# Weight-prefetch distances kept per trip, and the ScalarE schedule of the first block's up-projection phase rearranged

A Trainium2 kernel in raw Bass, reviewed for correctness before it was run.

## The reference

~~~python
import jax, jax.numpy as jnp
from jax import lax
import numpy as np
import math
D_MODEL = 2048
BATCH = 1
SEQ = 256
DEPTH = 1
PLE_DIM = 256
MIX_WIDTH = D_MODEL
HG_KEY = 128
HG_VAL = 128
HG_WIDTH = MIX_WIDTH // 2
HG_HEADS = HG_WIDTH // HG_KEY
ATT_HEAD_DIM = 128
ATT_WIDTH = MIX_WIDTH - HG_WIDTH
ATT_HEADS = ATT_WIDTH // ATT_HEAD_DIM
DILATED_BRANCHES = ((128, 1), (512, 4), (2048, 16))
ATT_BLOCK = 128
CHUNK = 64
D_FF = 5632
CONV_WIDTH = 3
EPS = 1e-6
IN_SIZES = (HG_WIDTH, HG_WIDTH, HG_WIDTH, HG_WIDTH, ATT_WIDTH, ATT_WIDTH, ATT_WIDTH)
IN_COLS = sum(IN_SIZES)
def rms_norm(x, w):
    x32 = x.astype(jnp.float32)
    y = x32 * lax.rsqrt(jnp.mean(x32 * x32, axis=-1, keepdims=True) + EPS)
    return (y * w.astype(jnp.float32)).astype(x.dtype)
def hgrn2_mixer(q_raw, f_raw, i_raw, g_raw, lb, norm_w):
    B, S, _ = q_raw.shape
    f32 = jnp.float32
    q = jax.nn.silu(q_raw.astype(f32)).reshape(B, S, HG_HEADS, HG_KEY)
    lbh = lb.astype(f32).reshape(HG_HEADS, HG_KEY)
    f = lbh + (1.0 - lbh) * jax.nn.sigmoid(f_raw.astype(f32).reshape(B, S, HG_HEADS, HG_KEY))
    k = 1.0 - f
    logf = jnp.log(f)
    v = i_raw.astype(f32).reshape(B, S, HG_HEADS, HG_VAL)
    n_chunks = S // CHUNK
    def to_chunks(t):
        return t.reshape(B, n_chunks, CHUNK, HG_HEADS, t.shape[-1]).transpose(1, 0, 3, 2, 4)
    qc, kc, vc = to_chunks(q), to_chunks(k), to_chunks(v)
    bc = jnp.cumsum(to_chunks(logf), axis=3)
    causal = jnp.tril(jnp.ones((CHUNK, CHUNK), dtype=bool))
    def step(state, xs):
        qt, kt, vt, bt = xs
        inter = jnp.einsum('bhck,bhkv->bhcv', qt * jnp.exp(bt), state)
        rel = bt[:, :, :, None, :] - bt[:, :, None, :, :]
        decay = jnp.exp(jnp.where(causal[:, :, None], rel, -jnp.inf))
        scores = jnp.einsum('bhtk,bhsk,bhtsk->bhts', qt, kt, decay)
        intra = jnp.einsum('bhts,bhsv->bhtv', scores, vt)
        b_last = bt[:, :, -1, :]
        new_state = jnp.exp(b_last)[..., None] * state + jnp.einsum(
            'bhsk,bhsv->bhkv', kt * jnp.exp(b_last[:, :, None, :] - bt), vt)
        return new_state, inter + intra
    s0 = jnp.zeros((B, HG_HEADS, HG_KEY, HG_VAL), f32)
    _, oc = lax.scan(step, s0, (qc, kc, vc, bc))
    o = oc.transpose(1, 0, 3, 2, 4).reshape(B, S, HG_HEADS, HG_VAL)
    o = o * lax.rsqrt(jnp.mean(o * o, axis=-1, keepdims=True) + EPS)
    o = o.reshape(B, S, HG_WIDTH) * norm_w.astype(f32) * jax.nn.silu(g_raw.astype(f32))
    return o.astype(q_raw.dtype)
def dilated_branch(q, k, v, window, dilation):
    B, Sp, H, E = q.shape
    span = window // dilation
    nb = Sp // dilation // ATT_BLOCK
    def to_blocks(t):
        return t.reshape(B, nb, ATT_BLOCK, dilation, H, E).transpose(0, 3, 4, 1, 2, 5)
    def with_prev(t):
        prev = jnp.pad(t[:, :, :, :-1], ((0, 0), (0, 0), (0, 0), (1, 0), (0, 0), (0, 0)))
        return jnp.concatenate([prev, t], axis=4)
    qb = to_blocks(q)
    kw, vw = with_prev(to_blocks(k)), with_prev(to_blocks(v))
    s = jnp.einsum('brhnqe,brhnke->brhnqk', qb, kw) * (E ** -0.5)
    qi = jnp.arange(ATT_BLOCK)[:, None]
    kj = jnp.arange(2 * ATT_BLOCK)[None, :]
    dist = ATT_BLOCK + qi - kj
    blk = jnp.arange(nb)[:, None, None]
    valid = (dist >= 0) & (dist <= span) & ((blk > 0) | (kj >= ATT_BLOCK)[None])
    s = jnp.where(valid, s, -jnp.inf)
    lse = jax.nn.logsumexp(s, axis=-1)
    o = jnp.einsum('brhnqk,brhnke->brhnqe', jnp.exp(s - lse[..., None]), vw)
    o = o.transpose(0, 3, 4, 1, 2, 5).reshape(B, Sp, H, E)
    lse = lse.transpose(0, 3, 4, 1, 2).reshape(B, Sp, H)
    return o, lse
def dilated_attention_mixer(q_raw, k_raw, v_raw):
    B, S, _ = q_raw.shape
    unit = ATT_BLOCK * max(d for _, d in DILATED_BRANCHES)
    Sp = -(-S // unit) * unit
    def prep(t):
        t = t.astype(jnp.float32).reshape(B, S, ATT_HEADS, ATT_HEAD_DIM)
        return jnp.pad(t, ((0, 0), (0, Sp - S), (0, 0), (0, 0)))
    q, k, v = prep(q_raw), prep(k_raw), prep(v_raw)
    branches = [dilated_branch(q, k, v, w, d) for w, d in DILATED_BRANCHES]
    outs = jnp.stack([o for o, _ in branches])
    lses = jnp.stack([l for _, l in branches])
    wts = jax.nn.softmax(lses, axis=0)
    o = jnp.einsum('nbsh,nbshe->bshe', wts, outs)[:, :S]
    return o.reshape(B, S, ATT_WIDTH).astype(q_raw.dtype)
def conv_gated_mlp(u, w_up, conv_w, conv_b, w_down):
    S = u.shape[1]
    up = u @ w_up
    pad = jnp.pad(up, ((0, 0), (CONV_WIDTH - 1, 0), (0, 0)))
    up = conv_b + sum(pad[:, j:j + S] * conv_w[j] for j in range(CONV_WIDTH))
    gate, val = jnp.split(up, 2, axis=-1)
    return (jax.nn.gelu(gate, approximate=True) * val) @ w_down
def first_inputs(seed: int = 0) -> dict:
    key = jax.random.key(seed)
    ks = jax.random.split(key, 20)
    f32 = jnp.float32
    def nrm(k, shape, scale):
        return jax.random.normal(k, shape, f32) * scale
    def gain(k, shape):
        return 1.0 + 0.05 * jax.random.normal(k, shape, f32)
    L = DEPTH
    return {
        'x': nrm(ks[0], (BATCH, SEQ, D_MODEL), 1.0),
        'p': nrm(ks[1], (DEPTH, BATCH, SEQ, PLE_DIM), 1.0),
        'ln_mix_pre': gain(ks[2], (L, D_MODEL)),
        'w_in': nrm(ks[3], (L, D_MODEL, IN_COLS), D_MODEL ** -0.5),
        'lb_logits': nrm(ks[4], (L, HG_WIDTH), 0.1),
        'hgrn_norm': gain(ks[5], (L, HG_WIDTH)),
        'w_out': nrm(ks[6], (L, MIX_WIDTH, D_MODEL), MIX_WIDTH ** -0.5),
        'ln_mix_post': gain(ks[7], (L, D_MODEL)),
        'ln_ffn_pre': gain(ks[8], (L, D_MODEL)),
        'w_up': nrm(ks[9], (L, D_MODEL, 2 * D_FF), D_MODEL ** -0.5),
        'conv_w': nrm(ks[10], (L, CONV_WIDTH, 2 * D_FF), CONV_WIDTH ** -0.5),
        'conv_b': nrm(ks[11], (L, 2 * D_FF), 0.02),
        'w_down': nrm(ks[12], (L, D_FF, D_MODEL), D_FF ** -0.5),
        'ln_ffn_post': gain(ks[13], (L, D_MODEL)),
        'w_pe': nrm(ks[14], (L, PLE_DIM, D_MODEL), PLE_DIM ** -0.5),
        'w_pg': nrm(ks[15], (L, D_MODEL, D_MODEL), D_MODEL ** -0.5),
    }
def first_block(x, p, ln_mix_pre, w_in, lb_logits, hgrn_norm, w_out, ln_mix_post,
              ln_ffn_pre, w_up, conv_w, conv_b, w_down, ln_ffn_post, w_pe, w_pg):
    lb_all = jnp.cumsum(jax.nn.softmax(lb_logits.astype(jnp.float32), axis=0), axis=0)
    lb_all = lb_all - lb_all[0]
    split_at = [int(c) for c in np.cumsum(IN_SIZES)[:-1]]
    h = x
    for l in range(DEPTH):
        u = rms_norm(h, ln_mix_pre[l])
        hq, hf, hi, hg, aq, ak, av = jnp.split(u @ w_in[l], split_at, axis=-1)
        o_rec = hgrn2_mixer(hq, hf, hi, hg, lb_all[l], hgrn_norm[l])
        o_att = dilated_attention_mixer(aq, ak, av)
        mixed = jnp.concatenate([o_rec, o_att], axis=-1) @ w_out[l]
        h = h + rms_norm(mixed, ln_mix_post[l])
        y = conv_gated_mlp(rms_norm(h, ln_ffn_pre[l]), w_up[l], conv_w[l], conv_b[l], w_down[l])
        h = h + rms_norm(y, ln_ffn_post[l])
        h = h + (p[l] @ w_pe[l]) * jax.nn.sigmoid(h @ w_pg[l])
    return h
Q_BLOCK = 128
MIX_WIDTH_2 = D_MODEL
DIFF_HEADS = 4
DIFF_QK_DIM = 128
DIFF_V_DIM = 2 * DIFF_QK_DIM
DIFF_WIDTH = DIFF_HEADS * DIFF_V_DIM
GMLP_CHUNK = 128
GMLP_GROUPS = 8
GMLP_GROUP_DIM = 128
GMLP_WIDTH = GMLP_GROUPS * GMLP_GROUP_DIM
IN_DIM = 3 * DIFF_HEADS * 2 * DIFF_QK_DIM // 2 * 2 // 2 * 1 + 0
IN_DIM = 2 * (DIFF_HEADS * 2 * DIFF_QK_DIM) + DIFF_WIDTH + 2 * GMLP_WIDTH
NUM_BUCKETS = 32
MAX_DISTANCE = 128
FFN_HIDDEN = ((8 * D_MODEL // 3 + 255) // 256) * 256
NEG_INF = -1e30
def rms_norm_2(x, g):
    x32 = x.astype(jnp.float32)
    y = x32 * lax.rsqrt(jnp.mean(x32 * x32, axis=-1, keepdims=True) + EPS)
    return (y * g.astype(jnp.float32)).astype(x.dtype)
def layer_norm(x, g, b):
    x32 = x.astype(jnp.float32)
    mu = jnp.mean(x32, axis=-1, keepdims=True)
    xc = x32 - mu
    y = xc * lax.rsqrt(jnp.mean(xc * xc, axis=-1, keepdims=True) + EPS)
    return (y * g.astype(jnp.float32) + b.astype(jnp.float32)).astype(x.dtype)
def t5_bucket(rel):
    half = NUM_BUCKETS // 2
    max_exact = half // 2
    ret = jnp.where(rel > 0, half, 0)
    n = jnp.abs(rel)
    nf = jnp.maximum(n, 1).astype(jnp.float32)
    large = max_exact + (jnp.log(nf / max_exact) / math.log(MAX_DISTANCE / max_exact)
                         * (half - max_exact)).astype(jnp.int32)
    large = jnp.minimum(large, half - 1)
    return ret + jnp.where(n < max_exact, n, large)
def diff_attention(q, k, v, lam, rel_bias):
    seq = q.shape[1]
    scale = DIFF_QK_DIM ** -0.5
    outs = []
    for blk in range(seq // Q_BLOCK):
        q0, q1 = blk * Q_BLOCK, (blk + 1) * Q_BLOCK
        qb, kb, vb = q[:, q0:q1], k[:, :q1], v[:, :q1]
        qpos = jnp.arange(q0, q1, dtype=jnp.int32)
        kpos = jnp.arange(q1, dtype=jnp.int32)
        logits = jnp.einsum('bqhmd,bkhmd->bhmqk', qb, kb).astype(jnp.float32) * scale
        bias = rel_bias[t5_bucket(kpos[None, :] - qpos[:, None])]
        bias = jnp.transpose(bias, (2, 0, 1)).astype(jnp.float32)
        mask = (kpos[None, :] // CHUNK) <= (qpos[:, None] // CHUNK)
        logits = jnp.where(mask, logits + bias[None, :, None], NEG_INF)
        probs = jax.nn.softmax(logits, axis=-1)
        attn = probs[:, :, 0] - lam * probs[:, :, 1]
        outs.append(jnp.einsum('bhqk,bkhe->bqhe', attn.astype(v.dtype), vb))
    return jnp.concatenate(outs, axis=1)
def gmlp_spatial_gate(u, vg, ln_g, ln_b, ws, bs):
    bsz, seq, _ = u.shape
    nb = seq // GMLP_CHUNK
    vn = layer_norm(vg, ln_g, ln_b).reshape(bsz, nb, GMLP_CHUNK, GMLP_GROUPS, GMLP_GROUP_DIM)
    pos = jnp.arange(GMLP_CHUNK)
    mask = (pos[None, :] // CHUNK) <= (pos[:, None] // CHUNK)
    ws_m = jnp.where(mask[None], ws, jnp.zeros_like(ws))
    s = jnp.einsum('gij,bnjgc->bnigc', ws_m, vn) + jnp.transpose(bs)[None, None, :, :, None]
    out = u.reshape(bsz, nb, GMLP_CHUNK, GMLP_GROUPS, GMLP_GROUP_DIM) * s
    return out.reshape(bsz, seq, GMLP_WIDTH)
def second_inputs(seed: int = 0) -> dict:
    key = jax.random.key(seed)
    ks = jax.random.split(key, 24)
    f32 = jnp.float32
    nrm = lambda k, shape, s: jax.random.normal(k, shape, f32) * s
    gain = lambda k, shape: 1.0 + 0.05 * jax.random.normal(k, shape, f32)
    return {
        "x": jax.random.normal(ks[0], (BATCH, SEQ, D_MODEL), f32),
        "p": jax.random.normal(ks[1], (DEPTH, BATCH, SEQ, PLE_DIM), f32),
        "w_in": nrm(ks[2], (DEPTH, D_MODEL, IN_DIM), D_MODEL ** -0.5),
        "w_out": nrm(ks[3], (DEPTH, MIX_WIDTH_2, D_MODEL), MIX_WIDTH_2 ** -0.5),
        "attn_norm_g": gain(ks[4], (DEPTH, D_MODEL)),
        "ffn_norm_g": gain(ks[5], (DEPTH, D_MODEL)),
        "final_norm_g": gain(ks[6], (D_MODEL,)),
        "lambda_q1": nrm(ks[7], (DEPTH, DIFF_QK_DIM), 0.1),
        "lambda_k1": nrm(ks[8], (DEPTH, DIFF_QK_DIM), 0.1),
        "lambda_q2": nrm(ks[9], (DEPTH, DIFF_QK_DIM), 0.1),
        "lambda_k2": nrm(ks[10], (DEPTH, DIFF_QK_DIM), 0.1),
        "subln_g": gain(ks[11], (DEPTH, DIFF_V_DIM)),
        "rel_bias": nrm(ks[12], (NUM_BUCKETS, DIFF_HEADS), 0.2),
        "gmlp_ln_g": gain(ks[13], (DEPTH, GMLP_WIDTH)),
        "gmlp_ln_b": nrm(ks[14], (DEPTH, GMLP_WIDTH), 0.02),
        "gmlp_ws": nrm(ks[15], (DEPTH, GMLP_GROUPS, GMLP_CHUNK, GMLP_CHUNK), GMLP_CHUNK ** -0.5),
        "gmlp_b": gain(ks[16], (DEPTH, GMLP_GROUPS, GMLP_CHUNK)),
        "ffn_w1": nrm(ks[17], (DEPTH, D_MODEL, FFN_HIDDEN), D_MODEL ** -0.5),
        "ffn_w3": nrm(ks[18], (DEPTH, D_MODEL, FFN_HIDDEN), D_MODEL ** -0.5),
        "ffn_w2": nrm(ks[19], (DEPTH, FFN_HIDDEN, D_MODEL), FFN_HIDDEN ** -0.5),
        "pl_w_up": nrm(ks[20], (DEPTH, PLE_DIM, D_MODEL), PLE_DIM ** -0.5),
        "pl_w_gate": nrm(ks[21], (DEPTH, D_MODEL, D_MODEL), D_MODEL ** -0.5),
    }
def second_block(x, p, w_in, w_out, attn_norm_g, ffn_norm_g, final_norm_g,
              lambda_q1, lambda_k1, lambda_q2, lambda_k2, subln_g, rel_bias,
              gmlp_ln_g, gmlp_ln_b, gmlp_ws, gmlp_b, ffn_w1, ffn_w3, ffn_w2,
              pl_w_up, pl_w_gate):
    bsz, seq, _ = x.shape
    qk_cols = DIFF_HEADS * 2 * DIFF_QK_DIM
    splits = [qk_cols, 2 * qk_cols, 2 * qk_cols + DIFF_WIDTH,
              2 * qk_cols + DIFF_WIDTH + GMLP_WIDTH]
    h = x
    for i in range(DEPTH):
        a = rms_norm_2(h, attn_norm_g[i])
        z = a @ w_in[i]
        zq, zk, zv, zu, zg = jnp.split(z, splits, axis=-1)
        q = zq.reshape(bsz, seq, DIFF_HEADS, 2, DIFF_QK_DIM)
        k = zk.reshape(bsz, seq, DIFF_HEADS, 2, DIFF_QK_DIM)
        v = zv.reshape(bsz, seq, DIFF_HEADS, DIFF_V_DIM)
        lam_init = 0.8 - 0.6 * math.exp(-0.3 * i)
        lam = (jnp.exp(jnp.sum(lambda_q1[i].astype(jnp.float32) * lambda_k1[i].astype(jnp.float32)))
               - jnp.exp(jnp.sum(lambda_q2[i].astype(jnp.float32) * lambda_k2[i].astype(jnp.float32)))
               + lam_init)
        o_diff = diff_attention(q, k, v, lam, rel_bias)
        o_diff = rms_norm_2(o_diff, subln_g[i]) * (1.0 - lam_init)
        o_diff = o_diff.reshape(bsz, seq, DIFF_WIDTH)
        o_gmlp = gmlp_spatial_gate(jax.nn.gelu(zu), jax.nn.gelu(zg),
                                   gmlp_ln_g[i], gmlp_ln_b[i], gmlp_ws[i], gmlp_b[i])
        mixed = jnp.concatenate([o_diff.astype(h.dtype), o_gmlp.astype(h.dtype)], axis=-1)
        h = h + mixed @ w_out[i]
        f = rms_norm_2(h, ffn_norm_g[i])
        h = h + (jax.nn.silu(f @ ffn_w1[i]) * (f @ ffn_w3[i])) @ ffn_w2[i]
        h = h + (p[i] @ pl_w_up[i]) * jax.nn.sigmoid(h @ pl_w_gate[i])
    return rms_norm_2(h, final_norm_g)
def setup_inputs(seed=0):
    out = dict(first_inputs(seed))
    for name, value in second_inputs(seed + 1).items():
        if name != "x":
            out[name + "_2"] = value
    return out
def reference(
    x, p, ln_mix_pre, w_in, lb_logits, hgrn_norm, w_out, ln_mix_post, ln_ffn_pre, w_up, conv_w,
    conv_b, w_down, ln_ffn_post, w_pe, w_pg, p_2, w_in_2, w_out_2, attn_norm_g_2, ffn_norm_g_2,
    final_norm_g_2, lambda_q1_2, lambda_k1_2, lambda_q2_2, lambda_k2_2, subln_g_2, rel_bias_2,
    gmlp_ln_g_2, gmlp_ln_b_2, gmlp_ws_2, gmlp_b_2, ffn_w1_2, ffn_w3_2, ffn_w2_2, pl_w_up_2,
    pl_w_gate_2,
):
    x = first_block(
        x, p, ln_mix_pre, w_in, lb_logits, hgrn_norm, w_out, ln_mix_post, ln_ffn_pre, w_up,
        conv_w, conv_b, w_down, ln_ffn_post, w_pe, w_pg,
    )
    return second_block(
        x, p_2, w_in_2, w_out_2, attn_norm_g_2, ffn_norm_g_2, final_norm_g_2, lambda_q1_2,
        lambda_k1_2, lambda_q2_2, lambda_k2_2, subln_g_2, rel_bias_2, gmlp_ln_g_2, gmlp_ln_b_2,
        gmlp_ws_2, gmlp_b_2, ffn_w1_2, ffn_w3_2, ffn_w2_2, pl_w_up_2, pl_w_gate_2,
    )
_drawn_inputs = setup_inputs
def setup_inputs(seed=0):
    import zlib
    import numpy as np
    out = dict(_drawn_inputs(seed))
    spreads = {}
    factors = {'conv_b': 2.922,
     'ffn_norm_g_2': 2.906,
     'lambda_q1_2': 5.532,
     'lambda_k2_2': 64.0,
     'subln_g_2': 3.622,
     'gmlp_ln_g_2': 5.632,
     'gmlp_ln_b_2': 23.254,
     'gmlp_b_2': 4.703}
    for name, (base, spread) in spreads.items():
        noise = np.random.default_rng([zlib.crc32(name.encode()), seed]).standard_normal(out[name].shape)
        drawn = base * np.exp(spread * noise) if base else spread * noise
        out[name] = __import__('jax').numpy.asarray(drawn.astype(out[name].dtype))
    for name, factor in factors.items():
        out[name] = (out[name] * factor).astype(out[name].dtype)
    return out
~~~

## The kernel before

This version passed the check below.

Parts that the change does not touch are left out, as marked.

~~~python
from contextlib import ExitStack
import concourse.bass as bass
import numpy as np
from concourse import mybir
ALU = mybir.AluOpType
ACT = mybir.ActivationFunctionType
AX = mybir.AxisListType
F32 = mybir.dt.float32
F32R = mybir.dt.float32r
U32 = mybir.dt.uint32
P = 128
S = 256
D = 2048
KT = D // P
FF = 5632
FT = FF // P
CH = 2048
HH = 8
CHUNK = 64
EPS = 1e-6
NEG = -1e30
OUT_ORDER = (2, 3, 0, 1)
IN1_ORDER = (1, 0, 4, 5, 6, 2, 3)
IN1_ROWS = 4
UP_TURNS = 22
COLUMN_PHASES = ("in2",)
NORMS = {"out1": 6, "down1": 20, "up": 34, "in2": 48, "glu": 62, "out": 76}
HALVES = {"out1": 6, "down1": 32, "down1b": 34, "pg1": 36, "out2": 44, "down2": 70, "down2b": 72, "pg2": 74}
NORM_NO = {"out1": 1, "up": 2, "down1": 3, "in2": 4, "glu": 5, "out": 6}
ROWS_SQUARED = {"up": 0, "in2": 4, "glu": 8, "out": 12}
H_READY = {"up": 0, "pg1": 4, "in2": 8, "glu": 12, "pg2": 16, "out": 20}
H_AFTER = {"out1": "up", "down1": "pg1", "pg1": "in2", "out2": "glu", "down2": "pg2", "pg2": "out"}
GAIN_ROW_NO = {"out1": 1, "down1": 2, "out": 3}
TURNED = {"in1": 0, "up": 4, "pg1": 8, "in2": 12, "glu": 16, "pg2": 20}
SPREAD = {"in1": 1, "in2": 2}
IN2_ORDER = (0, 1, 4, 2, 3)
BUCKETS, MAX_DIST = 32, 128
LOG_SPLIT = 2.0 ** -63
LAM_INIT = 0.8 - 0.6 * float(np.exp(-0.3 * 0))
PHASES = [("in1", 7, 8, 4), ("out1", 2, 8, 4), ("pe1", 1, 2, 1), ("up", 11, 8, 4), ("down1", 1, 22, 11),
          ("down1b", 1, 22, 11), ("pe2", 1, 2, 1), ("pg1", 2, 8, 4), ("in2", 5, 8, 4), ("out2", 2, 8, 4),
          ("glu", 11, 8, 4), ("down2", 1, 22, 11), ("down2b", 1, 22, 11), ("pg2", 2, 8, 4)]
OUT_PIECES = [(0, 0, 1024), (0, 1024, 1024), (1, 0, 512), (1, 512, 512), (1, 1024, 512)]
RAW = 4
SPLIT = 2
ROW_TILES = [[("ln_mix_pre", 16)],
             [("ln_ffn_pre", 16), ("attn_norm_g_2", 16), ("ffn_norm_g_2", 16), ("lb_logits", 8), ("hgrn_norm", 8)],
             [("subln_g_2", 2), ("conv_b", 88)],
             [("conv_w0", 88)], [("conv_w1", 88)], [("conv_w2", 88)]]
def bucket_runs():
    half, exact = BUCKETS // 2, BUCKETS // 4
    rel = np.arange(-(S - 1), P)
    n = np.abs(rel)
    ratio = np.maximum(n, 1).astype(np.float32) / np.float32(exact)
    grown = np.log(ratio) / np.float32(np.log(MAX_DIST / exact)) * np.float32(half - exact)
    large = np.minimum(exact + grown.astype(np.int32), half - 1)
    bucket = np.where(rel > 0, half, 0) + np.where(n < exact, n, large)
    edges = [0] + [c for c in range(1, len(rel)) if bucket[c] != bucket[c - 1]] + [len(rel)]
    return [(int(bucket[a]), a, b) for a, b in zip(edges, edges[1:])]
def stream_plan():
    plan, chunk, group, used = {}, 0, 0, [0] * RAW
    last = [None] * RAW
    for name, iters, body, per in PHASES:
        uses = [len(range(s, body, RAW)) for s in range(RAW)]
        back = [RAW] * body
        for i in range(iters):
            for j in range(body):
                c = chunk + i * body + j
                if last[j % RAW] is not None:
                    back[j] = min(back[j], c - last[j % RAW])
                last[j % RAW] = c
        plan[name] = dict(iters=iters, body=body, per=per, chunk=chunk, group=group,
                          used=list(used), uses=uses, back=back)
        chunk += iters * body
        group += 2 * IN1_ROWS if name == "in1" else 6 if name == "in2" else iters * 2 if name in COLUMN_PHASES else 0
        used = [u + iters * n for u, n in zip(used, uses)]
    return plan
def two_blocks_program(nc: bass.Bass, t: dict, out: bass.AP):
    plan = stream_plan()
    ctx = ExitStack()
    with ctx:
        def sb(name, shape, dt=F32):
            return ctx.enter_context(nc.sbuf_tensor(name, shape, dt))
        sems = {}
        def sem(name):
            if name not in sems:
                sems[name] = ctx.enter_context(nc.semaphore(name))
            return sems[name]
        raw = [sb(f"raw{i}", [P, CH]) for i in range(RAW)]
        w_hi = [sb(f"w_hi{i}", [P, CH], F32R) for i in range(SPLIT)]
        w_lo = [sb(f"w_lo{i}", [P, CH], F32R) for i in range(SPLIT)]
        h = sb("h", [P, 2 * D])
        with nc.sbuf_tensor("xa_work", [P, KT * 2 * S], F32) as xa_work:
            pass
        xa = sb("xa", [P, KT, 2 * S], F32R)
        with nc.sbuf_tensor("g_work", [P, FT * 2 * S], F32) as g_work:
            pass
        g = sb("g", [P, FT, 2 * S], F32R)
        cols = sb("cols", [P, 434])
        ident = sb("ident", [P, P])
        ones = sb("ones", [P, P])
        scale = sb("scale", [P, S])
        root = sb("root", [P, S])
        part = sb("part", [P, S])
        with nc.sbuf_tensor("ff", [P, 16, S], F32) as ff:
            pass
# ... lines 107 to 115 left out
        ps = ctx.enter_context(nc.psum_tensor("ps", [P, 8, 512], F32))
        embeds_dram = nc.dram_tensor("embeds", (2, P, 4096), F32, kind="Internal").ap()
        up_turned_dram = nc.dram_tensor("up_turned_rows", (P, 1024), F32, kind="Internal").ap()
        h_dram = nc.dram_tensor("h_rows", (3, P, 1024), F32, kind="Internal").ap()
        turned_dram = nc.dram_tensor("turned_rows", (P, 1024), F32, kind="Internal").ap()
        bias_dram = nc.dram_tensor("bias_rows", (4, 512), F32, kind="Internal").ap()
        col = {}
        at = 0
        for rows in ROW_TILES:
            for name, n in rows:
                col[name] = at
                at += n
        def c_of(name, first, n):
            return cols[:, col[name] + first:col[name] + first + n]
        def gw(a, n):
            return g_work[:, a:a + n]
# ... lines 132 to 173 left out
        pe_back = {"pe1": xw(0, 4096), "pe2": ffw(0, 4096)}
        pe_rows = {ph: [back[:, 1024 * n:1024 * (n + 1)] for n in range(4)] for ph, back in pe_back.items()}
        def row_tile(r):
            return gw(5888, P) if r == 0 else rows_in[:, r - 1, :]
# ... lines 178 to 204 left out
        p0 = gw(8192, 1024).rearrange("p (n k) -> p n k", n=8)
        p1 = ffw(2048, 2048).rearrange("p (n k) -> p n k", n=8)
        pt_att = gw(9216, 3072)
        av_tok = gw(12288, 2048).rearrange("p (n e) -> p n e", e=P)
        d0 = xw(0, 1024).rearrange("p (n k) -> p n k", n=8)
        d1 = xw(1024, 2048).rearrange("p (n k) -> p n k", n=8)
        def row_source(name):
            src = t["conv_w"][0, int(name[-1])] if name[:-1] == "conv_w" else \
                t[name] if name == "final_norm_g_2" else t[name][0]
            return src.rearrange("(n c) -> n c", c=P)
        NPH = [name for name, *_ in PHASES]
        block = ctx.enter_context(nc.Block())
        def chunk_no(ph, i, j):
            return plan[ph]["chunk"] + i * plan[ph]["body"] + j
        def iterations(eng, ph, body, peel=0, unroll=False, tail=0):
            n = plan[ph]["iters"]
            if unroll or n - peel - tail < 2:
                for i in range(n):
                    body(i)
                return
            for i in range(peel):
                body(i)
            with eng.Fori(peel, n - tail) as i:
                body(i)
            for i in range(n - tail, n):
                body(i)
        def steps(by_iteration):
            return lambda i: by_iteration[i]() if isinstance(i, int) and i in by_iteration else None
        def positions(by_chunk):
            return {j: steps({c // 8: f for c, f in by_chunk.items() if c % 8 == j}) for j in range(8)}
        def slot(l):
            return 18 + 3 * (l - 1)
        @block.sync
        def _(sp):
            def weight(w, k0, nk, c0, n):
                return w.rearrange("(k p) n -> p k n", p=P)[:, k0:k0 + nk, bass.ds(c0, n)]
            def load(ph, i, j, src):
                pl = plan[ph]
                s = j % RAW
                c = chunk_no(ph, i, j)
                if not (ph == "in1" and isinstance(i, int) and i == 0 and j < RAW):
                    sp.wait_ge(sem("w_lo_ready"), c - pl["back"][j] + 1)
                k = src.shape[1]
                sp.dma_start(raw[s][:, :].rearrange("p (k n) -> p k n", k=k), src).then_inc(sem(f"raw_landed{s}"), 16)
            def columns(ph, mats, width, kts=KT, at=None, order=None, peel=0, column=None, after=None):
                def body(i):
                    for j in range(plan[ph]["body"]):
                        if at and j in at:
                            at[j](i)
                        if ph == "in1" and isinstance(i, int) and i == 0 and j < RAW:
                            continue
                        gr, q = divmod(j, kts // 4)
                        w = mats[gr]
                        if order:
                            q = order[q]
                        load(ph, i, j, weight(w[0], 4 * q, 4, (column(i) if column else i * width) + w[1], 512))
                    if after:
                        after(i)
                iterations(sp, ph, body, peel=peel, unroll=order is not None)
            def embedding(ph, w):
                for j in range(2):
                    load(ph, 0, j, weight(w, 0, 2, 1024 * j, 1024))
            def x_part(c0, n, landed):
                for a in range(2):
                    sp.dma_start(x_in[:, a * D + c0:a * D + c0 + n], t["x"][0, a * P:(a + 1) * P, c0:c0 + n]).then_inc(sem(landed), 16)
            def first_weights(half, landed):
                sp.dma_start(raw[0][:, 1024 * half:1024 * (half + 1)].rearrange("p (k n) -> p k n", k=2),
                             weight(t["w_in"][0], 2 * half, 2, first_column, 512)).then_inc(sem(landed), 16)
            first_column = 1024 * IN1_ORDER[0]
            x_part(0, 256, "x_first_landed")
            first_weights(0, "first_half_landed")
            x_part(256, 256, "x_landed0")
            x_part(512, 512, "x_landed1")
            first_weights(1, "raw_landed0")
            load("in1", 0, 1, weight(t["w_in"][0], 4, 4, first_column, 512))
            x_part(1024, 1024, "x_landed2")
            for r in range(2, len(ROW_TILES)):
                a = 0
                for name, n in ROW_TILES[r]:
                    sp.dma_start(row_tile(r)[a:a + n, :], row_source(name)).then_inc(sem("more_rows_landed"), 16)
                    a += n
            for j in range(2, RAW):
                load("in1", 0, j, weight(t["w_in"][0], 4 * j, 4, first_column, 512))
            for n, name in enumerate(["lambda_q1_2", "lambda_k1_2", "lambda_q2_2", "lambda_k2_2"]):
                sp.dma_start(lam_in[:, n * P:(n + 1) * P], t[name].broadcast_to([P, P])).then_inc(sem("lam_landed"), 16)
            def store_bias():
                sp.wait_ge(sem("bias_row_ready"), 1)
                sp.dma_start(bias_dram[:, 0:S + P - 1], bias_row[0:4, 0:S + P - 1]).then_inc(sem("bias_stored"), 16)
            columns("in1", [(t["w_in"][0], 0), (t["w_in"][0], 512)], 1024, peel=7,
                    column=lambda i: 1024 * IN1_ORDER[i], after=lambda i: store_bias() if i == 0 else None)
            def load_row(name, src):
                sp.dma_start(gain_row[name], src.broadcast_to([P, D])).then_inc(sem("gain_row_landed"), 16)
# ... lines 297 to 308 left out
            def put_away(ph):
                no = int(ph[-1])
                sp.wait_ge(sem("pe_read"), 4 * no)
                sp.dma_start(embeds_dram[no - 1], pe_out[ph]).then_inc(sem("pe_stored"), 16)
            def take_back(ph):
                no = int(ph[-1])
                sp.wait_ge(sem("pe_stored"), 16 * no)
                sp.dma_start(pe_back[ph], embeds_dram[no - 1]).then_inc(sem("pe_loaded"), 16)
            def take_first(i):
# ... lines 318 to 340 left out
            def put_h(i):
                if isinstance(i, int) and i == 0:
                    sp.wait_ge(sem("turned"), TURNED["up"] + 4)
                    sp.wait_ge(sem("rows_squared"), ROWS_SQUARED["up"] + 4)
                    for n in range(3):
                        sp.dma_start(h_dram[n], h_parts[n]).then_inc(sem(f"h_put{min(n, 1)}"), 16)
                else:
                    take_up_blocks(i - 1, 1)
            def take_h(i):
                sp.wait_ge(sem("up_summed1"), plan["up"]["iters"])
                for n in range(3):
                    sp.dma_start(h_parts[n], h_dram[n]).then_inc(sem("h_back"), 16)
            def earlier(f):
                return lambda i: None if isinstance(i, int) and i == 0 else f(i)
            sp.wait_ge(sem("att_out"), 1)
            load_p(t["p"][0, 0].rearrange("(a p) d -> p a d", p=P))
            load_row("out1", t["ln_mix_post"])
            columns("out1", [(t["w_out"][0], 0), (t["w_out"][0], 512)], 1024, order=OUT_ORDER)
            embedding("pe1", t["w_pe"][0])
            columns("up", [(t["w_up"][0], 0), (t["w_up"][0], FF)], 512, peel=2,
                    at={1: earlier(lambda i: put_up_blocks(i - 1, 0)), 2: earlier(lambda i: take_up_blocks(i - 1, 0)),
                        5: earlier(lambda i: put_up_blocks(i - 1, 1)), 6: put_h},
                    after=lambda i: put_away("pe1") if isinstance(i, int) and i == 0 else None)
            w = t["w_down"][0]
            columns("down1", [(w, 0), (w, 512)], 1024, kts=FT,
# ... lines 366 to 370 left out
            columns("pg1", [(t["w_pg"][0], 0), (t["w_pg"][0], 512)], 1024,
                    peel=1,
                    at={5: lambda i: put_away("pe2") if i == 0 else None})
            sp.wait_ge(sem("pe_stored"), 32)
            for hd in range(4):
                skew = bass.AP(bias_dram.tensor, bias_dram.offset + hd * 512, [[1, P], [1, S]])
# ... lines 377 to 381 left out
            for n, name in enumerate(["gmlp_ln_g_2", "gmlp_ln_b_2"]):
                sp.dma_start(ln_rows[n], t[name].broadcast_to([P, 1024])).then_inc(sem("ln_rows_landed"), 16)
            columns("in2", [(t["w_in_2"][0], 0), (t["w_in_2"][0], 512)], 1024, peel=5,
                    column=lambda i: 1024 * IN2_ORDER[i])
            columns("out2", [(t["w_out_2"][0], 0), (t["w_out_2"][0], 512)], 1024)
            columns("glu", [(t["ffn_w1_2"][0], 0), (t["ffn_w3_2"][0], 0)], 512, peel=2,
                    at={6: earlier(put_blocks), 7: earlier(take_blocks)})
            w = t["ffn_w2_2"][0]
            columns("down2", [(w, 0), (w, 512)], 1024, kts=FT,
                    at={6: lambda i: put_blocks(plan["glu"]["iters"]), 7: lambda i: take_blocks(plan["glu"]["iters"]),
                        8: take_second})
            columns("down2b", [(w, 1024), (w, 1536)], 1024, kts=FT)
            columns("pg2", [(t["pl_w_gate_2"][0], 0), (t["pl_w_gate_2"][0], 512)], 1024, at={6: load_final_row}, peel=2)
            for no, (a, c0, n) in enumerate(OUT_PIECES):
                sp.wait_ge(sem("out_rows_too"), no + 1)
                sp.dma_start(out[0, a * P:(a + 1) * P, c0:c0 + n], final_rows[:, a, c0:c0 + n]).then_inc(sem("out_stored"), 16)
            sp.wait_ge(sem("out_stored"), 16 * (len(OUT_PIECES) + 1))
        ATT_SCALE = float(P) ** -0.5
        g_high = g[:, FT - KT:FT, :]
        FACTORS = {"in1": ("ln_mix_pre", xa), "out1": (None, g), "up": ("ln_ffn_pre", xa), "pg1": (None, g),
                   "in2": ("attn_norm_g_2", g_high), "out2": (None, g), "glu": ("ffn_norm_g_2", xa), "pg2": (None, xa)}
        FACTOR = {ph: 4 * n for n, ph in enumerate(FACTORS)}
# ... lines 404 to 415 left out
        def later_queries(l, n):
            m = 64 >> (l - 1)
            first = e_ring[l % 2][:, n * P + m:(n + 1) * P]
            return bass.AP(first.tensor, first.offset, [list(first.ap[0]), [1024 - m, 2], [2 * m, 64 // m], [1, m]])
        def x_bank(q):
            return 4 + 2 * (q % 2)
# ... lines 422 to 487 left out
        def _(act):
            A = nc.scalar.activation
            def high(ph, i, j):
                pl = plan[ph]
                s = j % RAW
                if j >= pl["body"]:
                    s, i, j = j - pl["body"], i + 1, j - pl["body"]
                c = chunk_no(ph, i, j)
                act.wait_ge(sem(f"raw_landed{s}"), (i * pl["uses"][s] + (pl["used"][s] + j // RAW + 1)) * 16)
                if c >= SPLIT if isinstance(c, int) else True:
                    act.wait_ge(sem("chunks_multiplied"), c - SPLIT + 1)
                A(w_hi[j % SPLIT][:, :], raw[s][:, :], ACT.Copy).then_inc(sem("w_hi_ready"), 1)
            def root_table(cell=63):
                A(stat[:, cell:cell + 1], eps[:, 0:1], ACT.Sqrt).then_inc(sem("table_loaded"), 1)
            def token_roots(name):
                at = NORMS[name]
                act.wait_ge(sem("tokens_summed"), NORM_NO[name])
# ... lines 505 to 531 left out
            def high_part(x, q, src):
                A(x[:, 4 * q:4 * q + 4, 0:S], src, ACT.Copy).then_inc(sem("factor_high"), 1)
            def first(f):
                return lambda i: f() if isinstance(i, int) and i == 0 else None
            def stream(ph, at=None, peel=0, unroll=False, tail=0, started=False, late=False):
                at = at or {}
                last = ph == NPH[-1]
                final = (plan[ph]["iters"] - 1, plan[ph]["body"] - 1)
                def body(i):
                    for j in range(plan[ph]["body"]):
                        if not (last and i == plan[ph]["iters"] - 1 and j + SPLIT >= plan[ph]["body"]) \
                                and not (late and (i, j) == final) and not (started and isinstance(i, int) and i == 0 and j == 0):
                            high(ph, i, j + SPLIT)
                        if j in at:
                            at[j](i)
                iterations(act, ph, body, peel=peel, unroll=last or unroll, tail=tail)
            act.dma_start(row_tile(0)[0:16, :], row_source("ln_mix_pre")).then_inc(sem("rows_landed"), 16)
            act.dma_start(rb_in[0:4, :], t["rel_bias_2"].rearrange("b h -> h b"),
# ... lines 550 to 687 left out
            mixed_square("out1", 3, 1, done("out1", 1, 7), HALVES["out1"] + 4)
            token_roots("out1")
            high("out1", 1, 9)
            embed_group("pe1", 0)
# ... lines 692 to 702 left out
            for q in range(1, 4):
                row_squares("up", q)
            def up_evacuation(i, gr):
                act.wait_ge(sem("chunks_multiplied"), done("up", i, 4 * gr + 3))
                act.wait_ge(sem("up_scale_ready"), 1)
                if isinstance(i, int) and (i, gr) == (0, 0):
                    act.wait_ge(sem("h_put0"), 16)
                else:
# ... lines 711 to 713 left out
                last.then_inc(sem("up_rows"), 1)
            def up_columns(i, gr):
                act.wait_ge(sem("blocks_loaded"), i * 128 + (64 * gr + 64))
                if not (isinstance(i, int) and i == 0):
                    act.wait_ge(*((sem("up_low"), i) if gr else (sem("up_conv0"), i * 8)))
                for a in range(2):
                    last = A(in_blocks(ff_sum[gr][:, :, a * P:(a + 1) * P]), staged_half(up_staged, a), ACT.Copy)
                last.then_inc(sem(f"up_summed{gr}"), 1)
            def affine(ph, gr):
                def f(i):
                    act.wait_ge(sem(f"{ph}_summed{gr}"), i + 1)
                    if not (isinstance(i, int) and i == 0):
                        act.wait_ge(sem("up_product"), i)
                    for n in range(4):
                        c = i * 4 + (44 * gr + n)
                        A(ff_out[gr][:, n, :], ff_sum[gr][:, n, :], ACT.Identity,
                          bias=cols[:, bass.ds(c + col["conv_b"], 1)],
                          scale=cols[:, bass.ds(c + col["conv_w2"], 1)]).then_inc(sem(f"{ph}_tap{gr}"), 1)
                return f
            def gelu_gate(i):
                act.wait_ge(sem("up_conv0"), i * 8 + 8)
                A(ff_out[0][:, :, :], ff_out[0][:, :, :], ACT.Gelu_apprx_tanh).then_inc(sem("up_gate_ready"), 1)
            def silu_gate(i):
                act.wait_ge(sem("chunks_multiplied"), done("glu", i, 3))
                act.wait_ge(sem("glu_scale_ready"), 1)
                if not (isinstance(i, int) and i == 0):
                    act.wait_ge(sem("glu_product"), i)
                for a in range(2):
                    last = A(glu_gate[:, a, :], bank(a), ACT.Silu, scale=tok[:, NORMS["glu"] + 12 + a:NORMS["glu"] + 13 + a])
                last.then_inc(sem("glu_gate_ready"), 1)
            def glu_high(i):
                act.wait_ge(sem("blocks_loaded"), i * 64 + 64 * (UP_TURNS + 1))
                for a in range(2):
                    last = A(in_blocks(g[:, bass.ds(i * 4, 4), a * P:(a + 1) * P]), staged_half(staged, a), ACT.Copy)
                last.then_inc(sem("glu_high"), 1)
            def product_high(i):
                act.wait_ge(sem("up_product"), i + 1)
                A(g[:, bass.ds(i * 4, 4), 0:S], ff_sum[1][:, :, :], ACT.Copy).then_inc(sem("up_high"), 1)
            def earlier_high(i):
                if not (isinstance(i, int) and i == 0):
                    act.wait_ge(sem("pe_stored"), 16)
                    product_high(i - 1)
            def earlier_glu(i):
                if not (isinstance(i, int) and i == 0):
                    glu_high(i - 1)
            def earlier(f):
                return lambda i: None if isinstance(i, int) and i == 0 else f(i - 1)
            def second_values(i):
                up_columns(i, 1)
                affine("up", 1)(i)
            stream("up", {0: lambda i: (first(lambda: token_roots("up"))(i), earlier(affine("up", 0))(i)),
                          2: earlier(second_values), 3: lambda i: (up_evacuation(i, 0), earlier(gelu_gate)(i)),
                          6: lambda i: up_columns(i, 0), 7: lambda i: (up_evacuation(i, 1), earlier_high(i))},
                   peel=1, started=True)
            ups = plan["up"]["iters"]
            stream("down1", unroll=True, at={
                0: lambda i: affine("up", 0)(ups - 1),
                2: lambda i: second_values(ups - 1),
                3: lambda i: gelu_gate(ups - 1),
                6: lambda i: product_high(ups - 1),
                9: lambda i: embed(2),
                10: lambda i: mixed_square("down1", 0, 0, done("down1", 0, 10), HALVES["down1"] + 1),
                21: lambda i: mixed_square("down1", 1, 1, done("down1", 0, 21), HALVES["down1"] + 2)})
            stream("down1b", unroll=True, late=True, at={
                10: lambda i: mixed_square("down1", 2, 0, done("down1b", 0, 10), HALVES["down1b"] + 1),
                20: lambda i: root_table()})
            mixed_square("down1", 3, 1, done("down1b", 0, 21), HALVES["down1b"] + 2)
            token_roots("down1")
            high("down1b", 0, 23)
            embed_group("pe2", 0)
            embed_group("pe2", 1)
            turned_high("pg1", 0)
            high("pe2", 0, SPLIT)
            embed_group("pe2", 2)
            turned_high("pg1", 1)
            embed_group("pe2", 3)
            high("pe2", 0, SPLIT + 1)
            turned_high("pg1", 2)
            high("pg1", 0, SPLIT)
            turned_high("pg1", 3)
            def sigmoid(ph, n):
                act.wait_ge(sem("chunks_multiplied"), done(ph, n // 2, 4 * (n % 2) + 3))
                if n >= 2:
                    act.wait_ge(sem("h_ready"), H_READY[H_AFTER[ph]] + n - 1)
                A(sigmoids[ph][n % 2], bank(2 * (n % 2), 2), ACT.Sigmoid).then_inc(sem("sigmoid_done"), 1)
            stream("pg1", unroll=True, started=True, late=True, at={
                0: steps({1: lambda: row_squares("in2", 1)}),
                1: steps({1: lambda: turned_high("in2", 1)}),
                3: lambda i: sigmoid("pg1", 2 * i),
                4: lambda i: row_squares("in2", 2 * i),
                5: lambda i: turned_high("in2", 2 * i),
                7: steps({0: lambda: sigmoid("pg1", 1)})})
            sigmoid("pg1", 3)
# ... lines 807 to 858 left out
            stream("in2", unroll=True, at=positions({
                0: lambda: (turned_high("in2", 3), row_squares("in2", 3)),
                1: lambda: token_roots("in2"),
                6: masks_turned,
                19: lambda: gate_gelu(0),
# ... lines 864 to 874 left out
            stream("out2", unroll=True, at={
# ... lines 876 to 878 left out
                5: lambda i: turned_high("glu", 2 * i)})
            stream("glu", {0: first(lambda: (turned_high("glu", 3), row_squares("glu", 3))),
                           1: first(lambda: token_roots("glu")), 2: earlier_glu, 3: silu_gate}, peel=1)
            glus = plan["glu"]["iters"]
            stream("down2", unroll=True, at={
# ... lines 884 to 919 left out
        def _(pe):
            mm = nc.tensor.matmul
            def turn(ph, q):
                if ph == "in1" and q:
                    pe.wait_ge(sem(f"x_landed{min(q, 2)}"), 32)
                if ph != "in1" or q >= 2:
                    pe.wait_ge(sem("factor_ready"), FACTOR[ph] + max(0, q - 1))
# ... lines 927 to 971 left out
            def group_free(ph, i, gr):
# ... lines 973 to 981 left out
                elif ph == "out1":
                    if i == 0:
                        pe.wait_ge(sem("rows_read"), 5 + gr)
                    else:
                        mixed_done(gr + 1)
                elif ph == "up" and isinstance(i, int) and i == 0:
                    pe.wait_ge(sem("pe_read"), 3 + gr)
                elif ph == "up":
                    pe.wait_ge(sem("up_rows"), i * 2 + (gr - 1))
                elif ph == "down1":
                    pe.wait_ge(sem("up_rows"), plan["up"]["iters"] * 2 + (gr - 1))
                elif ph == "glu" and isinstance(i, int) and i == 0:
                    pe.wait_ge(sem("h_ready"), H_READY["glu"] + 3 + gr)
                elif ph in ("glu", "down2"):
# ... lines 996 to 1013 left out
                elif ph == "in2" and i > 2:
                    pe.wait_ge(sem("rows_read"), 2 * i + gr + 1)
                elif gr == 0 and isinstance(i, int) and i == 0:
                    rows_done(ph, 3)
                else:
                    pe.wait_ge(sem("banks_read"), first_groups + i * 2 + (gr - 1))
            def last_chunks(x, gr, i, j0):
# ... lines 1021 to 1027 left out
                part_of(j0, 1, 0, 2)
                pe.wait_ge(sem("w_lo_ready"), chunk_no(NPH[-1], i, j0 + 1) + 1)
                part_of(j0 + 1, 0, 0, 4).then_inc(sem("half_multiplied"), 1)
                part_of(j0, 1, 2, 2).then_inc(sem("chunks_multiplied"), 1)
                part_of(j0 + 1, 1, 0, 4).then_inc(sem("chunks_multiplied"), 1)
            def stream(ph, x, ready=None, order=None, at=None, middle=None, tail=0, peel=0, unroll=False, inside=None):
                pl = plan[ph]
                per = pl["per"]
                name, base = ready
                def body(i):
                    for j in range(pl["body"]):
                        gr, q = divmod(j, per)
                        if at and j in at:
# ... lines 1041 to 1049 left out
                        else:
                            pe.wait_ge(sem("w_lo_ready"), chunk_no(ph, i, j) + 1)
                        hi = w_hi[j % SPLIT][:, :].rearrange("p (k n) -> p k n", k=4)
                        lo = w_lo[j % SPLIT][:, :].rearrange("p (k n) -> p k n", k=4)
                        x0 = 4 * (order[q] if order else q)
                        begun = isinstance(i, int) and i == 0
                        rows = ph == "in1" and i >= IN1_ROWS or ph == "in2" and i in (2, 3) or \
                            ph not in ("in1",) + COLUMN_PHASES
                        narrow = ph == "in1" and i >= 2 or ph == "in2" and i == 4
                        if (ph, i, j) == ("in1", 0, 0):
                            for k in range(4):
                                if k == 2:
                                    pe.wait_ge(sem("factor_ready"), 1)
                                    pe.wait_ge(sem("w_lo_ready"), 1)
                                for n in range(4):
                                    last = by_columns(0, n, k, x[:, k, :], hi, lo, k == 0, False)
                            last.then_inc(sem("chunks_multiplied"), 1)
                            continue
                        if ph == NPH[-1] and i == pl["iters"] - 1 and j >= pl["body"] - 2:
                            if j == pl["body"] - 2:
                                last_chunks(x, gr, i, j)
                            continue
# ... lines 1072 to 1096 left out
                        last.then_inc(sem("chunks_multiplied"), 1)
                iterations(pe, ph, body, peel=1 if ph in SPREAD else peel, tail=tail, unroll=unroll or ph == "in2")
            def embedding(ph, after, turned):
                no = int(ph[-1])
                pe.wait_ge(sem("p_ready"), no)
                for j in range(2):
                    pe.wait_ge(sem("w_lo_ready"), chunk_no(ph, 0, j) + 1)
                    hi = w_hi[j][:, :].rearrange("p (k n) -> p k n", k=2)
                    lo = w_lo[j][:, :].rearrange("p (k n) -> p k n", k=2)
# ... lines 1106 to 1122 left out
            def later_rows():
                pe.wait_ge(sem("factor_ready"), 3)
                pe.wait_ge(sem("more_rows_landed"), 16 * sum(len(r) for r in ROW_TILES[1:]))
                turn_rows(5, 1, len(ROW_TILES))
            def turn_rows(b, first, last_):
                at = 0
                for r in range(first, last_):
                    n = sum(k for _, k in ROW_TILES[r])
                    last = nc.tensor.transpose(bank(b)[:, at:at + n], row_tile(r)[0:n, :], ident[0:n, 0:n])
                    at += n
                last.then_inc(sem("cols_transposed"), 1)
            def keep_awake(first, n):
                for k in range(first, first + n):
                    nc.tensor.transpose(bank(k // 4 % 3)[:, k % 4 * P:(k % 4 + 1) * P], ident[:, :], ident[:, :])
            keep_awake(0, 8)
# ... lines 1138 to 1253 left out
            embedding("pe1", 3, "up")
            stream("up", xa, ("factor_ready", FACTOR["up"]), peel=1,
                   inside={(0, 2): lambda: turn("up", 2), (1, 0): lambda: turn("up", 3)})
            stream("down1", g, ("up_low", 0), unroll=True, at={9: lambda i: transpose_p("down1", 2)})
# ... lines 1258 to 1262 left out
            G = plan["in2"]["group"]
# ... lines 1264 to 1334 left out
        def _(dve):
            V = nc.vector
# ... lines 1337 to 1341 left out
            def low(ph, i, j):
# ... lines 1343 to 1346 left out
                V.tensor_tensor(w_lo[j % SPLIT][:, :], raw[j % RAW][:, :], w_hi[j % SPLIT][:, :].bitcast(F32),
                                ALU.subtract).then_inc(sem("w_lo_ready"), 1)
            highs = [0]
            def token_sums(name):
# ... lines 1351 to 1404 left out
            def low_part(x, q, src):
                highs[0] += 1
                dve.wait_ge(sem("factor_high"), highs[0])
                V.tensor_tensor(x[:, 4 * q:4 * q + 4, S:2 * S], src, x[:, 4 * q:4 * q + 4, 0:S].bitcast(F32),
                                ALU.subtract).then_inc(sem("factor_ready"), 1)
            def first(f):
                return lambda i: f() if isinstance(i, int) and i == 0 else None
            def stream(ph, evac=None, peel=0, at=None, unroll=False, tail=0, started=False, before=None, early=False):
                pl = plan[ph]
                last = ph == NPH[-1]
# ... lines 1415 to 1532 left out
            def split_gate():
                dve.wait_ge(sem("f_ready"), 8)
                V.tensor_scalar(e_ring[0], zf, LOG_SPLIT, None, ALU.max).then_inc(sem("f_split"), 1)
                V.tensor_scalar(e_ring[1], zf, 1.0 / LOG_SPLIT, 1.0, ALU.mult, ALU.min).then_inc(sem("f_split"), 1)
            def keys():
                V.tensor_scalar(hg_k, zf, -1.0, 1.0, ALU.mult, ALU.add).then_inc(sem("keys_ready"), 1)
            def log_sum():
                dve.wait_ge(sem("f_logs"), 2)
                V.tensor_tensor(e_ring[0], e_ring[0], e_ring[1], ALU.add).then_inc(sem("log_ready"), 1)
            def scan(first):
                if first == 0:
                    dve.wait_ge(sem("masks_ready"), 1)
# ... lines 1545 to 1948 left out
_INS = ["x", "p", "ln_mix_pre", "w_in", "lb_logits", "hgrn_norm", "w_out", "ln_mix_post", "ln_ffn_pre", "w_up", "conv_w",
# ... lines 1950 to 1953 left out
def kernel(**inputs):
# ... lines 1955 to 1960 left out
    for name in _INS:
        a = _np.ascontiguousarray(inputs[name])
        arrays[f"in_{name}_dram"] = a
        args[name] = nc.dram_tensor(f"in_{name}_dram", a.shape, _mybir.dt.from_np(a.dtype), kind="ExternalInput").ap()
    out = nc.dram_tensor("out_0_dram", (1, S, D), _mybir.dt.float32, kind="ExternalOutput").ap()
# ... lines 1966 to 1969 left out
~~~

## The change

The load plan now keeps one slot-reuse distance for a phase's first trip and another for its later trips. A short distance caused by a two-chunk embedding phase therefore no longer throttles the prefetch of every later trip. In the up phase, ScalarE evacuates the second column group from PSUM before it waits for the first group's turned blocks to return from DRAM. The high half of each gated product is taken at the start of a later trip, two trips behind, with two trips peeled and the leftover product handled at the start of down1.

~~~diff
--- before.py
+++ after.py
@@ -61,14 +61,14 @@
     plan, chunk, group, used = {}, 0, 0, [0] * RAW
     last = [None] * RAW
     for name, iters, body, per in PHASES:
         uses = [len(range(s, body, RAW)) for s in range(RAW)]
-        back = [RAW] * body
+        back = [[RAW] * body for _ in range(2)]
         for i in range(iters):
             for j in range(body):
                 c = chunk + i * body + j
                 if last[j % RAW] is not None:
-                    back[j] = min(back[j], c - last[j % RAW])
+                    back[min(i, 1)][j] = min(back[min(i, 1)][j], c - last[j % RAW])
                 last[j % RAW] = c
         plan[name] = dict(iters=iters, body=body, per=per, chunk=chunk, group=group,
                           used=list(used), uses=uses, back=back)
         chunk += iters * body
@@ -237,14 +237,16 @@
         @block.sync
         def _(sp):
             def weight(w, k0, nk, c0, n):
                 return w.rearrange("(k p) n -> p k n", p=P)[:, k0:k0 + nk, bass.ds(c0, n)]
-            def load(ph, i, j, src):
+            def load(ph, i, j, src, peeled=True):
                 pl = plan[ph]
                 s = j % RAW
                 c = chunk_no(ph, i, j)
                 if not (ph == "in1" and isinstance(i, int) and i == 0 and j < RAW):
-                    sp.wait_ge(sem("w_lo_ready"), c - pl["back"][j] + 1)
+                    back = pl["back"][i > 0][j] if isinstance(i, int) else \
+                        pl["back"][1][j] if peeled else min(pl["back"][0][j], pl["back"][1][j])
+                    sp.wait_ge(sem("w_lo_ready"), c - back + 1)
                 k = src.shape[1]
                 sp.dma_start(raw[s][:, :].rearrange("p (k n) -> p k n", k=k), src).then_inc(sem(f"raw_landed{s}"), 16)
             def columns(ph, mats, width, kts=KT, at=None, order=None, peel=0, column=None, after=None):
                 def body(i):
@@ -256,9 +258,9 @@
                         gr, q = divmod(j, kts // 4)
                         w = mats[gr]
                         if order:
                             q = order[q]
-                        load(ph, i, j, weight(w[0], 4 * q, 4, (column(i) if column else i * width) + w[1], 512))
+                        load(ph, i, j, weight(w[0], 4 * q, 4, (column(i) if column else i * width) + w[1], 512), peel > 0)
                     if after:
                         after(i)
                 iterations(sp, ph, body, peel=peel, unroll=order is not None)
             def embedding(ph, w):
@@ -748,27 +750,26 @@
                 last.then_inc(sem("glu_high"), 1)
             def product_high(i):
                 act.wait_ge(sem("up_product"), i + 1)
                 A(g[:, bass.ds(i * 4, 4), 0:S], ff_sum[1][:, :, :], ACT.Copy).then_inc(sem("up_high"), 1)
-            def earlier_high(i):
-                if not (isinstance(i, int) and i == 0):
-                    act.wait_ge(sem("pe_stored"), 16)
-                    product_high(i - 1)
             def earlier_glu(i):
                 if not (isinstance(i, int) and i == 0):
                     glu_high(i - 1)
-            def earlier(f):
-                return lambda i: None if isinstance(i, int) and i == 0 else f(i - 1)
+            def earlier(f, n=1):
+                return lambda i: None if isinstance(i, int) and i < n else f(i - n)
             def second_values(i):
                 up_columns(i, 1)
                 affine("up", 1)(i)
-            stream("up", {0: lambda i: (first(lambda: token_roots("up"))(i), earlier(affine("up", 0))(i)),
+            def product_high_stored(i):
+                act.wait_ge(sem("pe_stored"), 16)
+                product_high(i)
+            stream("up", {0: lambda i: (first(lambda: token_roots("up"))(i), earlier(affine("up", 0))(i), earlier(product_high_stored, 2)(i)),
                           2: earlier(second_values), 3: lambda i: (up_evacuation(i, 0), earlier(gelu_gate)(i)),
-                          6: lambda i: up_columns(i, 0), 7: lambda i: (up_evacuation(i, 1), earlier_high(i))},
-                   peel=1, started=True)
+                          7: lambda i: (up_evacuation(i, 1), up_columns(i, 0))},
+                   peel=2, started=True)
             ups = plan["up"]["iters"]
             stream("down1", unroll=True, at={
-                0: lambda i: affine("up", 0)(ups - 1),
+                0: lambda i: (affine("up", 0)(ups - 1), product_high(ups - 2)),
                 2: lambda i: second_values(ups - 1),
                 3: lambda i: gelu_gate(ups - 1),
                 6: lambda i: product_high(ups - 1),
                 9: lambda i: embed(2),
~~~

## The check

The check is the build for the chip, then a run in the instruction-level simulator with its race detector on. The run must end, and the outputs must be finite and agree with the reference within bounds. The ways it can end:

A. it passes
B. a data race: two accesses to the same memory (SBUF, PSUM or DRAM) that nothing orders, a PSUM bank conflict among them
C. a semaphore race: a wait that different increments can meet, or an increment or clear that is not ordered with a wait and can change what the wait sees
D. deadlock or hang: instructions wait on each other for ever, whether the build finds the cycle, the simulator stops, or the run times out
E. NaN or inf turns up in an output or on the way
F. wrong values: finite, but they differ from the reference by more than the check allows
G. a read of memory that was never written or still holds another tile's data, or an access out of bounds
H. the build refuses the kernel: no space, an operand or instruction that the hardware rules do not allow, or a check of the builder such as low-precision accumulation
I. the chip stops the program with an error

## The review, before the run

**Raw slots and `w_lo_ready`.** SP's DMA writes `raw[s]`; ACT (`high`) and DVE (`low`) read it. The order is `sp.wait_ge(sem("w_lo_ready"), c - back + 1)`.
- `up` follows `pe1` (two chunks, slots 0 and 1), so on trip 0 slots 0 and 1 were last used two chunks back and `back[0]` is 2 there. Slots 2 and 3 were last used six back and are clamped to 4, which waits for a later chunk and is safe.
- On trips 1 to 10 the body is 8, so the previous user is exactly four back and `back[1]` is 4. `w_lo_ready >= c-3` says chunk c-4 is split, which also implies ACT read it.
- Bodies of 2 and 22 have one trip and integer `i == 0`, so they take `back[0]`, as before.
- `up` and `glu` peel 2 on SP, so their loops start at trip 2 and `back[1]` is right. `out2` loops from 0 with no peel and takes the minimum. `pg1`, `in2` and `pg2` are fully unrolled with integers.

Each slot still has one DMA in flight per `raw_landed` semaphore.

**Lag of two in `up` on ACT.** `peel=2` makes trips 0 and 1 integers, so `earlier(..., 2)` skips exactly those. Trips 2 to 10 run products 0 to 8, `down1` position 0 runs `product_high(ups - 2)` = 9, and position 6 runs 10. That is eleven `up_high` increments, in order. `pe_stored` is awaited before product 0 and holds afterwards.

**`ff_sum[1]`.** `product_high(i-2)` reads it at (i,0). The next ACT write is `up_columns(i-1,1)` at (i,2), which waits `up_low >= i-1`. The low half follows `up_high`, so both readers are finished. `affine(i-1)` already waits `up_product >= i-1`, so `product_high(i-2)` adds no new wait on the product.

**`up_low` and DVE.** The place of the low half is not shown. ACT now raises `up_high` for product i-1 after `high(i+1,2)`, which needs chunk (i+1,0) multiplied. Before, it needed only (i,7). If DVE waited for that product before splitting chunk (i+1,0), the two would wait on each other for ever. A low half placed at (i+1,0) to (i+1,2), or a DVE stream that splits ahead, is safe. The old placement would have stalled PE every trip had DVE waited at (i,7), so such a wait in DVE's stream is unlikely. `up_columns(i,1)` at (i+1,2) needs `up_low >= i`.

**Evacuation before columns at position 7.** `up_evacuation(i,1)` needs chunk (i,7) and a hidden wait on its row buffer, probably that put (i,0) is stored. SP issues that put at (i+1,1) after `up_rows` reaches 2i+1, which ACT gives at (i,3). `up_columns(i,0)` needs `blocks_loaded >= 128i+64`, from the take at SP (i+1,2). Neither depends on what ACT does later, so there is no cycle.

**Lost implied ordering: the least trusted place.** Formerly `up_rows` of group 1 implied that `up_columns(i,0)` had run, and so that take (i,0) had landed. It no longer does. Put (i,1) overwrites `up_turned_dram` and take (i,1) overwrites `up_staged`. Both now need explicit waits on `blocks_loaded` and `up_summed0`, in lines not shown. As the Trainium skill's "DMA: Bandwidth & Descriptors" page says, queue order does not order dependent DMAs. Overlapping takes would also share `blocks_loaded`. `take_h` waits on `up_summed1` explicitly, and `up_evacuation` has its own else branch for row reuse. Both suggest the style is explicit.

**First trip and `h`.** `up_evacuation(0,0)` waits `h_put0`. Evacuation (0,1) now precedes any `blocks_loaded` wait, which is safe if both groups share one row buffer, as the single special case suggests.

**PSUM.** `group_free` uses `up_rows` counts, which still run in group order. Nothing else touches the banks.

**Shapes, dtypes, numerics.** These are unchanged: same operations on the same slices. `bass.ds((i-2)*4, 4)` covers 0 to 32 in the loop.

Chances: A 66, B 13, C 3, D 13, E 1, F 2, G 1, H 1, I 0.
Forecast: A

## The result

The version failed with a data race.

~~~text
RaceCondition: Single-core race (core 0)
WRITE(up_turned_rows) without proper synchronization with prior op READ(up_turned_rows) that updates blocks_loaded to 16, but this WRITE only waited on blocks_loaded >= 0. Both are SDMA packets (numbered per (queue, engine) ring, over the whole run, in the order their producers registered them): prior is packets on HWDGE queue of SP (qSPDynamicHW) engines 0,1,2,3,4,5,6,7,8,9,10,11,12,13,14,15 (#110 on engine 0); current is packets on HWDGE queue of SP (qSPDynamicHW) engines 0,1,2,3,4,5,6,7,8,9,10,11,12,13,14,15 (#117 on engine 0): the two DMAs spray these bytes over their engines differently ( [cut]
Prior Instruction I-249 :  SP DMACopy wait:S[blocks_stored]>=16 out=[dt.float32@h_set+2048:[[4096, 32], [256, 4], [1, 256]]] in=[dt.float32@up_turned_rows_set:[[1024, 32], [32768, 4], [1, 256]]] queue=qSPDynamicHW mode=Copy oob_is_err=True cce_op=AluOpType.bypass single_packet=False ant_dge_precooked=True  update:S[blocks_loaded]+=16
Current Instruction I-260 :  SP DMACopy wait:S[blocks_turned]>=2 out=[dt.float32@up_turned_rows_set:[[1024, 128], [1, 1024]]] in=[dt.float32@h_set+1024:[[4096, 128], [1, 1024]]] queue=qSPDynamicHW mode=Copy oob_is_err=True cce_op=AluOpType.bypass single_packet=False ant_dge_precooked=True  update:S[blocks_stored]+=16
~~~

## The repair

A later version passed the same check. Against the failing version:

~~~diff
--- before.py
+++ after.py
@@ -758,19 +758,19 @@
                 return lambda i: None if isinstance(i, int) and i < n else f(i - n)
             def second_values(i):
                 up_columns(i, 1)
                 affine("up", 1)(i)
             def product_high_stored(i):
                 act.wait_ge(sem("pe_stored"), 16)
                 product_high(i)
             stream("up", {0: lambda i: (first(lambda: token_roots("up"))(i), earlier(affine("up", 0))(i), earlier(product_high_stored, 2)(i)),
                           2: earlier(second_values), 3: lambda i: (up_evacuation(i, 0), earlier(gelu_gate)(i)),
-                          7: lambda i: (up_evacuation(i, 1), up_columns(i, 0))},
+                          7: lambda i: (up_columns(i, 0), up_evacuation(i, 1))},
                    peel=2, started=True)
             ups = plan["up"]["iters"]
             stream("down1", unroll=True, at={
                 0: lambda i: (affine("up", 0)(ups - 1), product_high(ups - 2)),
                 2: lambda i: second_values(ups - 1),
                 3: lambda i: gelu_gate(ups - 1),
                 6: lambda i: product_high(ups - 1),
                 9: lambda i: embed(2),
                 10: lambda i: mixed_square("down1", 0, 0, done("down1", 0, 10), HALVES["down1"] + 1),
~~~

## Why

**The fault.** It is the order of two calls in ScalarE's `up` stream: `7: lambda i: (up_evacuation(i, 1), up_columns(i, 0))`. `up_columns(i, 0)` holds the wait `act.wait_ge(sem("blocks_loaded"), i * 128 + (64 * gr + 64))`. `up_evacuation` ends with `last.then_inc(sem("up_rows"), 1)`.

Before the change, `6: lambda i: up_columns(i, 0)` stood ahead of the evacuation at position 7. The second `up_rows` increment of a trip could therefore not happen until group 0's turned blocks had come back from DRAM.

**SP's side.** Both groups go through one DRAM buffer. In SP's code order for trip 1 of `up`:

1. `put_up_blocks(i - 1, 0)` at position 1.
2. `take_up_blocks(i - 1, 0)` at position 2.
3. `put_up_blocks(i - 1, 1)` at position 5.

For i = 1 that is put (0,0), take (0,0), put (0,1).

**Mapping the message.** The prior instruction, I-249, reads `up_turned_rows` and raises `blocks_loaded` to 16. Its pattern covers 32 partitions, and a half counts 64, so it is the first of four copies of take (0,0). The current instruction, I-260, writes the whole of `up_turned_rows` and waits only `blocks_turned >= 2`. That is put (0,1).

The line that turns `up_rows` into `blocks_turned` is left out. The two runs fit one chain: evacuation of group 1, its blocks turned, `blocks_turned` 2, put (0,1).

In the old order that chain began after `blocks_loaded >= 64`. In the new order it begins before any wait on `blocks_loaded`, which is the tool's "only waited on blocks_loaded >= 0". Put (0,1) may overwrite rows that take (0,0) is still reading. Being on the same SP queue does not help, because the tool says the two DMAs spray the bytes over their engines differently.

**Why only this direction.** The next reuse, put (i+1,0) after take (i,1), keeps its cover. `up_columns(i,1)` runs at position 2 of trip i+1, through `second_values`. `up_evacuation(i+1,0)` runs at position 3.

**The repair.** One line changes: `7: lambda i: (up_columns(i, 0), up_evacuation(i, 1))`. ScalarE again waits for all 64 increments of take (i,0) before it raises `up_rows` for group 1. Every later put (i,1) inherits that wait through the chain.

This cures the fault rather than silencing the check, since the write now really follows the completed read. The ordering remains implied: no shown line puts a `blocks_loaded` wait on the put itself.

**Not involved.** The per-trip `back` distances, the `peeled` argument, `peel=2`, the two-trip lag of `product_high` and the extra product in `down1` all remain in the version that passed.

**Not settled.** The failing run stopped at its first race. It does not show whether the swap also exposed `up_staged`, or let takes (i,0) and (i,1) overlap on `blocks_loaded`. An explicit `blocks_loaded` wait on SP before put (i,1), with the new order kept, might also remove this race; not run.

## On a chip

It could do harm: if the put's write lands before an engine has finished reading for the take, the rows of group 0 not yet read are replaced by group 1's and the values can be wrong. The Trainium skill's "DMA: Bandwidth & Descriptors" page says nothing orders DMAs across the 16 engines, and that completion semaphores are the ordering an author has. How often the window would be hit is not shown: the rest of the take and three weight loads lie between the two reported DMAs on SP.

## The review in hindsight

The review found the cause and then forecast A. It wrote that "Formerly `up_rows` of group 1 implied that `up_columns(i,0)` had run, and so that take (i,0) had landed. It no longer does", and that put (i,1) overwrites `up_turned_dram`. That is the reported race.

The step that went wrong came next. It said that explicit waits are now needed "in lines not shown", and closed the doubt with "Both suggest the style is explicit". The evidence was `take_h`, which waits on a different semaphore for a different buffer, and a branch in `up_evacuation`.

The body of `put_up_blocks` is left out, so missing its wait is no fault. The printed code still leaned the other way. The diff adds no wait on SP. An explicit `blocks_loaded` wait in the put would have been redundant in the old order, which passed. In the `up` stream the only printed wait on `blocks_loaded` is the one in `up_columns`, and the change moved its group 0 use behind group 1's `up_rows` increment. B deserved far more than 13.

The lag of two and the `back` distances were judged consistently with the repaired run, which keeps that code. The claim that evacuation before columns makes no cycle was not tested to the end, since the failing run stopped at the race and the repair drops that order.

## What to carry to other kernels

When a change moves a wait behind an increment on one engine, list everything downstream of that increment: each of those instructions may have relied on the wait without naming it. A staging buffer shared by two groups needs an order from "read completed" to "next write", and issuing both DMAs on the same queue does not give it when the two DMAs spray the bytes over their engines differently. If the diff removes an implied order and adds no wait, take the order as lost until a line shows otherwise.
